# A change to a kernel

A Trainium2 kernel in raw Bass. Each change is traced through the code before it is run; then its result is given, and at the end why.

## The inputs

From the reference program:

~~~python
D_MODEL = 1024
BATCH = 1
SEQ = 256
DEPTH = 1
RET_HEADS = 8
RET_DK = 64
RET_DV = 128
RET_CHUNK = 128
ROPE_BASE = 10000.0
SB_HEADS = 8
SB_DH = 64
SB_BLOCK = 128
PEER_HEADS = 8
N_KEYS = 128
N_EXPERTS = N_KEYS * N_KEYS
PEER_TOPK = 16
PEER_DKEY = 256
PEER_CHUNK = 128
EPS = 1e-6
RET_QK = RET_HEADS * RET_DK
RET_V = RET_HEADS * RET_DV
SB_W = SB_HEADS * SB_DH
IN_SIZES = (RET_QK, RET_QK, RET_V, RET_V, SB_W, SB_W, SB_W, D_MODEL, D_MODEL)
IN_WIDTH = sum(IN_SIZES)
DEPTH_2 = 2
CHUNK = 64
N_MIXERS = 2
N_A_LAYERS = (DEPTH_2 + 1) // 2
N_B_LAYERS = DEPTH_2 // 2
SGU_CHUNK = 2 * CHUNK
SGU_HALF = D_MODEL
SGU_GROUPS = 16
SGU_GROUP_DIM = SGU_HALF // SGU_GROUPS
RWKV_HEAD_DIM = 64
RWKV_HEADS = D_MODEL // RWKV_HEAD_DIM
DECAY_LORA = 64
AAA_LORA = 64
GATE_LORA = 160
GN_EPS = 64e-5
N_SHIFT_MIX = 6
FFN_DIM = 2816
CONV_WIDTH = 3
RMS_EPS = 1e-6
_drawn_inputs = setup_inputs
def setup_inputs(seed=0):
    out = dict(first_inputs(seed))
    for name, value in second_inputs(seed + 1).items():
        if name != "x":
            out[name + "_2"] = value
    return out
def setup_inputs(seed=0):
    import zlib
    import numpy as np
    out = dict(_drawn_inputs(seed))
    spreads = {}
    factors = {'ret_k_norm': 2.995,
     'ret_group_norm': 2.78,
     'sb_q_norm': 3.978,
     'sb_k_norm': 4.257,
     'sgu_b_in_2': 3.666,
     'sgu_g_v_2': 5.213,
     'rwkv_w1_2': 8.0,
     'rwkv_w2_2': 8.0,
     'rwkv_a0_2': 3.331,
     'rwkv_a1_2': 8.0,
     'rwkv_a2_2': 8.0,
     'rwkv_k_k_2': 3.266,
     'rwkv_ln_w_2': 3.01,
     'rwkv_ln_b_2': 7.784,
     'ffn_conv_b_2': 3.216}
    for name, (base, spread) in spreads.items():
        noise = np.random.default_rng([zlib.crc32(name.encode()), seed]).standard_normal(out[name].shape)
        drawn = base * np.exp(spread * noise) if base else spread * noise
        out[name] = __import__('jax').numpy.asarray(drawn.astype(out[name].dtype))
    for name, factor in factors.items():
        out[name] = (out[name] * factor).astype(out[name].dtype)
    return out
~~~

## The kernel

This version passes the check below. Parts that the changes do not touch are left out, as marked.

~~~python
import numpy as np
import concourse.bass as bass
from concourse import mybir
P = 128
D = 1024
KT = D // P
SEQ = 256
TC = SEQ // P
HEADS = 8
DK = 64
DV = 128
N_KEYS = 128
TOPK = 16
SLOTS = HEADS * TOPK
F = 2816
FBLOCKS = F // 256
RCH = 64
NRC = SEQ // RCH
PAIRS = 8
# ... lines 20 to 34 left out
CONST_AT = {}
# ... lines 36 to 62 left out
SPLIT_UNITS = [n for n in range(N_UNITS) if n not in WHOLE_UNITS]
HOST_ORDER = ("WIN", "BRET", "BSB", "WOUT", "WQ", "SV", "SU", "WS", "SOUT", "R", "K", "LORA1", "LORA2", "V", "GATE1", "GATE2", "WO")
IN_RING = {}
# ... lines 66 to 68 left out
SLOT_OF = [n % RAW_SLOTS if n < UNIT_AT["LORA1"] else (n - UNIT_AT["LORA1"]) % RAW_SLOTS for n in range(N_UNITS)]
BEFORE = [max([m for m in range(n) if SLOT_OF[m] == SLOT_OF[n]], default=None) for n in range(N_UNITS)]
N_WIN = 13
ROWS_RING = 8
# ... lines 73 to 76 left out
        self.at = {}
# ... lines 78 to 82 left out
        while self.next in self.held:
# ... lines 84 to 87 left out
        self.at[name] = (b, self.uses[b], self.fills[b])
        self.uses[b] += 1
        return self.at[name]
class Steps:
    def __init__(self, eng, sem):
        self.eng, self.sem, self.n = eng, sem, 0
    def mark(self, ins):
        ins.then_inc(self.sem, 1)
        self.n += 1
    def sync(self):
        self.eng.wait_ge(self.sem, self.n)
# ... lines 99 to 101 left out
def build(nc, d_x, d_const, d_param, d_rows, d_ring, d_k12, d_u, d_v, d_up, d_down, d_brow, d_final, d_out, upto=99):
    plan = BankPlan()
    sems = {}
    def S(name):
        if name not in sems:
            sems[name] = nc.alloc_semaphore(name)
        return sems[name]
    base = (nc.sbuf_base + 31) // 32 * 32
    total = (nc.sbuf_base + nc.sbuf_bytes_remaining - base) // 4
    def view(name, at, shape, dt=F32):
        return nc.alloc_sbuf_tensor_at(name, [P] + list(shape), dt, offset=base + 4 * at)
    at = 0
    def keep(name, shape, dt=F32):
        nonlocal at
# ... lines 116 to 118 left out
        t = view(name, at, shape, dt)
        at += n
# ... lines 121 to 123 left out
    K12_AT = at
# ... lines 125 to 127 left out
    XN_AT = at - TC * D
    XT = keep("XT", [KT, SEQ])
    XT_AT = at - KT * SEQ
    QK_GAIN_AT = at
    qk_gain = keep("qk_gain", [4, DK])
    stat = keep("stat", [512])
    EXTRA_AT = at
    at += 1536
    RING_AT = at
# ... lines 137 to 147 left out
    def C(name):
        a, w = CONST_AT[name]
        return const[:, a:a + w]
# ... lines 151 to 155 left out
    ident = C("ident")
    decay = C("decay").rearrange("p (h i) -> p h i", h=HEADS)
    cos, sin = (C(n).rearrange("p (c f) -> p c f", c=TC) for n in ("cos", "sin"))
# ... lines 159 to 171 left out
    assert a + 2048 <= total
# ... lines 173 to 181 left out
    oh = view("oh", a, [2, SLOTS, TOPK])
    a += 4096
    sc = view("sc", a, [TC, 16, N_KEYS])
    a += 4096
    cand = view("cand", a, [TC, HEADS, TOPK, TOPK])
    a += 4096
    top_v = view("top_v", a, [TC, 16, TOPK])
    a += 512
    top_i = view("top_i", a, [TC, 16, TOPK], U32)
    a += 512
    best = view("best", a, [TC, HEADS, TOPK])
    a += 256
    pos = view("pos", a, [TC, SLOTS], U32)
    a += 256
    pos12 = view("pos12", a, [2, TC, SLOTS], U32)
    a += 512
    pos12f = view("pos12f", a, [2, TC, SLOTS])
    a += 512
    pick = view("pick", a, [3, TC, SLOTS])
# ... lines 201 to 207 stand in the diff
    rows_at = [U_AT + D * i for i in range(ROWS_RING - 1)] + [EXTRA_AT]
    assert U_AT + D * (ROWS_RING - 1) <= total
    rows_raw = [view(f"rows_raw{i}", w, [D]) for i, w in enumerate(rows_at)]
    rows_lo = [view(f"rows_lo{i}", w, [D], F32R) for i, w in enumerate(rows_at)]
    rows_hi = [view(f"rows_hi{i}", XN_AT + D * i, [D], F32R) for i in range(2)]
    rows_hi_f = [t[:, :].bitcast(F32) for t in rows_hi]
# ... lines 214 to 220 stand in the diff
    pickT = [view("keys1T", QK_GAIN_AT, [SEQ]), keys2_weightT[:, 0, :], keys2_weightT[:, 1, :]]
    ROWS_AT = CONST_AT["cos"][0]
    MASKS_AT = CONST_AT["up_to"][0]
    onehot1 = view("onehot1", ROWS_AT, [4, N_KEYS])
# ... lines 225 to 231 stand in the diff
    b_v = view("b_v", BROW_AT, [D])
    b_s = view("b_s", BROW_AT + 1024, [8, P])
    ln_w = view("ln_w", BROW_AT + 2048, [PAIRS, DK])
    ln_b = view("ln_b", BROW_AT + 2560, [PAIRS, DK])
    uT = view("uT", ARENA_AT, [KT, SEQ])
# ... lines 237 to 247 left out
    xf_lo, xf_hi = x_lo, xu_hi
# ... lines 249 to 251 left out
    assert first_slots == [[2, 3], [0, 1]]
# ... lines 253 to 304 left out
    assert COMPACT_AT + 3 * P <= MASKS_AT
    ident_c = view("ident_c", CONST_AT["iota"][0], [DK])
# ... lines 307 to 325 left out
    PS = [nc.alloc_psum_tensor(f"bank{b}", [P, 512], F32) for b in range(8)]
# ... lines 327 to 340 left out
    def wait_drained(eng, name):
        b, k, _ = plan.at[name]
        eng.wait_ge(drained[b], k + 1)
    def drain(name, ins):
        ins.then_inc(drained[plan.at[name][0]], 1)
# ... lines 346 to 377 left out
    def bc(ap, shape):
        return ap.to_broadcast([P] + list(shape))
    with nc.Block() as block:
        @block.tensor
        def _(pe):
# ... lines 383 to 388 left out
            def full(name, ins):
                ins.then_inc(filled[plan.at[name][0]], 1)
# ... lines 391 to 393 left out
            def parts(n, kt):
                h = SPLIT_UNITS.index(n)
                hi, lo = (w[:, :].rearrange("p (k n) -> p k n", k=kt) for w in (hi_tile(h), unit_lo[SLOT_OF[n]]))
                return hi, lo, lambda: pe.wait_ge(S("unit_hi_ready"), h + 1), lambda: pe.wait_ge(S("unit_lo_ready"), h + 1)
# ... lines 398 to 414 left out
            def rows_first(name, n, x_hi_, x_lo_, i, groups):
# ... lines 416 to 418 left out
                for g, group in enumerate(groups):
                    units = [parts(n + half, 4) for half in group]
                    for c in range(TC):
                        if c and g == 0 and i:
                            transposes_of_tokens(i, c)
                        for half, (hi, _, wait_hi, _) in zip(group, units):
# ... lines 425 to 438 left out
                for half, (_, lo, _, wait_lo) in lows:
# ... lines 440 to 451 left out
            def rows(name, n, j, x_hi_, x_lo_, halves=2, arrived=None, tokens_last=False, between=None):
                outs = [fill((name, j, c)) for c in range(TC)]
                for half in range(halves):
                    hi, lo, wait_hi, wait_lo = parts(n + half, 4)
# ... lines 456 to 491 left out
            def cols(name, n, b, x_hi_, x_lo_, arrived=None):
                hi, lo, wait_hi, wait_lo = parts(n, KT)
# ... lines 494 to 564 left out
            def stick_sums(half):
                pe.wait_ge(S("softplus_ready"), half + 1)
                for h in range(4):
                    o = fill(("cum", 4 * half + h))
                    mm(o[:, 0:256], C("from_on"), SP[:, h, 0:256], start=True, stop=False)
                    mm(o[:, 128:256], C("ones"), SP[:, h, 256:384], start=False, stop=True)
                    full(("cum", 4 * half + h), mm(o[:, 256:384], C("from_on"), SP[:, h, 256:384], start=True, stop=True))
# ... lines 572 to 597 left out
            for j in range(N_WIN):
# ... lines 599 to 611 left out
                if 8 <= j <= 11:
                    ret_values(2 * j - 16)
                    ret_values(2 * j - 15)
                    plan.hold([("ry", h) for h in range(max(0, 2 * j - 18), 2 * j - 14)])
                if j == N_WIN - 1:
                    plan.hold([("proj", j, c) for c in range(TC)])
# ... lines 618 to 620 left out
                if 8 <= j <= 11:
                    plan.hold([("ry", 2 * j - 16), ("ry", 2 * j - 15)])
# ... lines 623 to 634 left out
            plan.hold([])
# ... lines 636 to 646 left out
            first_cols("pq", UNIT_AT["WQ"], xu_hi, x_lo, 1)
            for b in range(2, 8):
                cols("pq", UNIT_AT["WQ"] + b, b, xu_hi, x_lo)
            pe.wait_ge(S("k12_loaded"), 16)
            plan.next = 0
            for g in range(4):
                for b in (2 * g, 2 * g + 1):
                    wait_drained(pe, ("pq", b))
                for c in range(TC):
                    o = fill(("ps", c, g))
                    for j in range(4):
# ... lines 658 to 664 stand in the diff
                else:
                    pe.wait_ge(S("hidden_used"), t - 3)
# ... lines 667 to 680 stand in the diff
                    hidden(i * ROWS_RING + q, q, first)
            hidden_round(0, True)
            with pe.Fori(1, PICK_ROUND) as i:
                hidden_round(i)
            plan.next = 4
            for c in range(TC):
                pe.wait_ge(S("pick_ready"), c + 1)
                o = fill(("pk", c))
                for j in range(3):
                    t = nc.tensor.transpose(o[:, j * P:(j + 1) * P], pick[:, j, c, :], ident)
                full(("pk", c), t)
            for i in range(PICK_ROUND, HALF_ROUND):
                hidden_round(i)
            def gate_group(group, q):
                pe.wait_ge(S("onehots_ready"), group + 1)
                for j in range(4):
                    t = mm(PS[6 + q % 2][:, j * N_KEYS:(j + 1) * N_KEYS], onehot2[:, j, :], onehot1[:, j, :], start=True, stop=True)
                t.then_inc(S("gates_filled"), 1)
            for b in (6, 7):
# ... lines 700 to 710 stand in the diff
                return
            out_bank = lambda c, h: PS[4 + 2 * c + h][:, :]
            half_rows = lambda w, h: w[:, h * 512:(h + 1) * 512]
            tokens = lambda w, c: w[:, c * P:(c + 1) * P]
            whole_tile = [(c, h) for c in range(TC) for h in range(2)]
            def output(t, q, places=whole_tile, first=False, last=False):
                pe.wait_ge(S("a_hi_ready"), t + 1)
                for c, h in places:
                    mm(out_bank(c, h), tokens(a_hi[q % 2], c), half_rows(rows_hi[q % 2], h), start=first, stop=False, skip_group_check=True)
                pe.wait_ge(S("a_lo_ready"), t + 1)
                for c, h in places:
                    mm(out_bank(c, h), tokens(a_lo[q % 2], c), half_rows(rows_hi[q % 2], h), start=False, stop=False, skip_group_check=True)
                pe.wait_ge(S("v_lo_ready"), t + 1)
                for c, h in places:
                    m = mm(out_bank(c, h), tokens(a_hi[q % 2], c), half_rows(rows_lo[q], h), start=False, stop=last, skip_group_check=True)
# ... lines 726 to 728 left out
            pe.wait_ge(S("gates_applied"), GROUPS)
# ... lines 730 to 741 left out
            plan.next = 0
# ... lines 743 to 767 left out
            def cols_by_parts(name, n, b, x_hi_, x_lo_, hi_arrived, lo_arrived):
                hi, lo, wait_hi, wait_lo = parts(n, KT)
# ... lines 770 to 773 left out
                for k in range(KT):
                    hi_arrived(k)
                    for m in range(2):
                        mm(out_(m), tile(hi, k, m), x_hi_[:, k, :], start=k == 0 and m == 0, stop=False, skip_group_check=True)
                wait_lo()
                for k in range(KT):
                    for m in range(2):
                        mm(out_(m), tile(lo, k, m), x_hi_[:, k, :], start=False, stop=False, skip_group_check=True)
                for k in range(KT):
                    lo_arrived(k)
                    for m in range(2):
                        t = mm(out_(m), tile(hi, k, m), x_lo_[:, k, :], start=False, stop=k == KT - 1, skip_group_check=True)
                full((name, b), t)
                release_when_filled(n, (name, b))
            def feed_forward(l):
                plan.held = {0, 1, 2, 3} | {plan.at[("wo2" if l else "so", 1, c)][0] for c in range(TC)}
                transposes_of_norm(3 + 2 * l)
                plan.held = set()
                turned = {plan.at[("xt", 3 + 2 * l, b)][0] for b in range(4)}
                for b in set(range(8)) - turned:
                    pe.wait_ge(drained[b], plan.uses[b])
# ... lines 795 to 814 left out
                def up(n, s, before):
                    for v in range(2):
                        pe.wait_ge(S(f"up_hi{v}_ready"), n + (base_ + 1))
                        for m in range(2):
                            j = 2 * v + m
                            o = PS[j]
                            pe.wait_ge(S("up_used"), before * 4 + (4 * base_ + j + 1))
                            tile = lambda w, k: w[s][v][:, k, m * P:(m + 1) * P]
                            lo = up_lo[l]
# ... lines 824 to 1093 left out
            def out_rows(j, c):
                o = fill(("wo2", j, c))
                for half in range(2):
                    n = UNIT_AT["WO"] + 2 * j + half
                    hi, lo, wait_hi, wait_lo = parts(n, 4)
# ... lines 1099 to 1127 left out
        def _(sp):
            def load(n, free=False):
                if BEFORE[n] is not None and not free:
                    wait_released(sp, BEFORE[n])
                raw, src = unit_raw[SLOT_OF[n]], d_ring[IN_RING[n]]
                if n == UNIT_AT["LORA1"]:
                    for i in range(2):
                        sp.dma_start(lora1[:, 0, :, i, :], src[:, 512 * i:512 * i + 512].rearrange("p (k n) -> p k n", k=KT)).then_inc(raw_loaded[SLOT_OF[n]], 16)
                elif n == UNIT_AT["LORA2"]:
                    for i in range(2):
                        sp.dma_start(raw[DK * i:DK * i + DK, 0:D], src[0:DK, D * i:D * i + D]).then_inc(raw_loaded[SLOT_OF[n]], 16)
                else:
                    sp.dma_start(raw[:, :], src).then_inc(raw_loaded[SLOT_OF[n]], 16)
# ... lines 1141 to 1156 left out
            if upto >= 3:
# ... lines 1158 to 1162 left out
                with sp.Fori(1, N_KEYS // ROWS_RING) as i:
                    for q in range(ROWS_RING):
                        sp.wait_ge(S("hidden_filled"), i * ROWS_RING + (q + 1 - ROWS_RING))
                        sp.dma_start(rows_raw[q][:, :], d_u[i * ROWS_RING + q]).then_inc(S(f"u{q}_loaded"), 16)
            if upto >= 4:
                for q in range(ROWS_RING):
                    sp.wait_ge(S("hidden_filled"), N_KEYS - ROWS_RING + q + 1)
# ... lines 1170 to 1177 left out
                for n in range(RAW_SLOTS):
                    if upto >= 5 and n == 0:
                        sp.wait_ge(S("gates_applied"), GROUPS)
                        sp.dma_start(const[:, MASKS_AT:], d_const[:, MASKS_AT:]).then_inc(S("masks_loaded"), 16)
                    if upto >= 5:
                        sp.wait_ge(S("rows_used"), HALF_TILES)
# ... lines 1184 to 1193 left out
            def feed_loads(l):
# ... lines 1195 to 1204 left out
                before = UNIT_AT["WO" if l else "SOUT"]
# ... lines 1206 to 1208 left out
                wait_released(sp, before)
# ... lines 1210 to 1224 left out
            if upto >= 7:
# ... lines 1226 to 1237 left out
                for c in range(NRC):
                    for par in range(2):
                        src = vtok[RCH * (c % 2):RCH * (c % 2) + RCH, c // 2, :].rearrange("p (m q v) -> p m q v", m=PAIRS, q=2)[:, :, par, :]
                        sp.dma_start(vst[RCH * par:RCH * par + RCH, c, :, :], src).then_inc(S("vst_loaded"), 16)
# ... lines 1242 to 1265 left out
        def _(act):
# ... lines 1267 to 1290 left out
            def norm_split(i, gain, banks=range(4)):
                hi = xu_hi if i in (1, 3, 5) else x_hi
# ... lines 1293 to 1298 left out
            def units_ahead(last):
                while made[0] <= last:
# ... lines 1301 to 1308 left out
                    A(hi_tile(h)[:, :], unit_raw[SLOT_OF[n]][:, :], ACT.Copy).then_inc(S("unit_hi_ready"), 1)
            def copy(name, dst):
                o = wait_filled(act, name)
                drain(name, A(dst, o[:, :], ACT.Copy))
# ... lines 1313 to 1316 left out
            A(unit_hi[0][:, 0:1024], unit_raw[0][:, 0:1024], ACT.Copy).then_inc(S("first_half_hi_ready"), 1)
            wait_loaded(act, 0)
            A(unit_hi[0][:, 1024:], unit_raw[0][:, 1024:], ACT.Copy).then_inc(S("unit_hi_ready"), 1)
# ... lines 1320 to 1328 left out
            def rows_squared(p):
                for n in range(2):
                    h = 2 * p + n
                    act.wait_ge(S("ret_centred"), h + 1)
                    o = PS[plan.at[("ry", h)][0]]
# ... lines 1334 to 1341 left out
            for j in range(N_WIN):
# ... lines 1343 to 1380 left out
                if j in (8, 10):
                    act.wait_ge(S("minus_abs_ready"), (j - 6) // 2)
                    step(A(SP[:, :, :], SP[:, :, :], ACT.Exp))
                    A(SP[:, :, :], SP[:, :, :], ACT.Ln, bias=C("ones")[:, 0:1]).then_inc(S("ln_ready"), 1)
# ... lines 1385 to 1404 left out
            for b in range(8):
                units_ahead(min(UNIT_AT["WQ"] + 3 + b, UNIT_AT["SV"] - 1))
                if b % 2:
                    copy(("pq", b), qT[:, 2 * b:2 * b + 2, :])
            for g in range(4):
# ... lines 1410 to 1435 stand in the diff
            for c in range(TC):
# ... lines 1437 to 1453 stand in the diff
            half_round(HALF_ROUND, True)
            with act.Fori(HALF_ROUND + 1, N_KEYS // ROWS_RING) as i:
                half_round(i)
            hidden_lo_part(N_KEYS - 2, ROWS_RING - 2)
            hidden_gelu_of_sum(N_KEYS - 2, ROWS_RING - 2)
            hidden_lo_part(N_KEYS - 1, ROWS_RING - 1)
            if upto < 4:
                return
            def output_round(i, first=False):
                for q in range(ROWS_RING):
# ... lines 1464 to 1467 left out
                    A(rows_hi[q % 2][:, :], rows_raw[q][:, :], ACT.Copy).then_inc(S("v_hi_ready"), 1)
                    if first and q == 0:
                        act.wait_ge(S("gates_applied"), GROUPS)
                        act.wait_ge(S("hidden_filled"), N_KEYS)
                    A(a_hi[q % 2][:, :], table[:, t, :], ACT.Copy).then_inc(S("a_hi_ready"), 1)
                    if first and q == 0:
                        hidden_gelu_of_sum(N_KEYS - 1, ROWS_RING - 1)
                    if first and q == 2:
                        act.wait_ge(S("hidden_in_table"), N_KEYS - HALF_TILES)
# ... lines 1477 to 1488 left out
            for j in range(2):
                units_ahead(UNIT_AT["SV"] + 4 + 2 * j)
                for c in range(TC):
                    wait_drained(act, ("sv", j, c))
                    step.mark(A(vv[:, c, j * 512:(j + 1) * 512], vv[:, c, j * 512:(j + 1) * 512], ACT.Gelu))
# ... lines 1494 to 1505 left out
            for b in range(4):
# ... lines 1507 to 1509 left out
                A(y_hi[:, 2 * b:2 * b + 2, :], PS[plan.at[("sp", b)][0]][:, :], ACT.Copy).then_inc(S("y_hi_ready"), 1)
# ... lines 1511 to 1514 left out
            def feed_forward(l):
                base_ = FBLOCKS * l
                at_ = PARAM_AT[f"conv{l}"]
                before = (16 * 6 * l, 16 * 5 * l)
                def hi_up(n, s, turn, half=None):
                    for v in range(2) if half is None else (half,):
                        act.wait_ge(S(f"up{s}{v}_loaded"), turn + (before[s] + 16))
                        A(whole(up_hi[s][v]), whole(up_raw[l][s][v]), ACT.Copy).then_inc(S(f"up_hi{v}_ready"), 1)
                def hi_down(n, s, turn):
                    act.wait_ge(S(f"down{s}_loaded"), turn + (before[s] + 16))
                    A(whole(down_hi[s]), whole(down_raw[s]), ACT.Copy).then_inc(S("down_hi_ready"), 1)
                def block_(n, s, first):
                    if not first:
                        act.wait_ge(S("h_raw_ready"), n + (base_ - 1))
                    for j in range(4):
                        act.wait_ge(S("up_filled"), n * 4 + (4 * base_ + j + 1))
                        A(acc[:, s, j, :], PS[j][:, 0:SEQ], ACT.Copy).then_inc(S("tap2_ready"), 1)
                        act.wait_ge(S("z_added"), n * 4 + (4 * base_ + j + 1))
                        tap = lambda k: param[:, bass.ds(n * 16 + (at_ + 4 * j + k), 1)]
                        A(acc[:, s, j, :], PS[j][:, SEQ:], ACT.Identity, scale=tap(2), bias=tap(3)).then_inc(S("tap2_ready"), 1)
# ... lines 1535 to 1537 left out
                    A(whole(h_hi[s]), whole(h_raw[s]), ACT.Copy).then_inc(S("h_hi_ready"), 1)
# ... lines 1539 to 1569 left out
            for b in range(4):
                o = wait_filled(act, ("xt", 4, b))
                A(XT[:, 2 * b:2 * b + 2, :], o[:, :].rearrange("p (m t) -> p m t", m=2), ACT.Copy).then_inc(S("xt_copied"), 1)
            def mix_hi_of(name):
                _, x, _ = mixes[MIX.index(name)]
                for k in range(KT):
                    act.wait_ge(S("mix_ready"), KT * MIX.index(name) + k + 1)
                    A(splits[name][0][:, k, :], x[:, k, :], ACT.Copy, scale=col("norm_mix1", k)).then_inc(S("mx_hi_ready"), 1)
# ... lines 1578 to 1581 left out
            drain(("lora1",), A(lora[64:128, 0, :], o[64:128, 0:SEQ], ACT.Copy))
# ... lines 1583 to 1667 left out
            def bonus_sums(c):
                o = wait_filled(act, ("bo", c))
                drain(("bo", c), A(bonus[:, c, :], o[:, 0:PAIRS], ACT.Copy))
# ... lines 1671 to 1702 left out
            def yg_hi_of(th):
                for b in range(2):
                    act.wait_ge(S("yg_ready"), 2 * th + b + 1)
                    o = PS[plan.at[("yt", th, b)][0]]
                    A(yg_hi[:, 4 * b:4 * b + 4, th * P:(th + 1) * P], o[:, :].rearrange("p (j t) -> p j t", j=4), ACT.Copy).then_inc(S("yg_hi_ready"), 1)
# ... lines 1708 to 1717 left out
        def _(ve):
# ... lines 1719 to 1755 left out
            def lo_of(name, dst, hi, gain=None):
                o = wait_filled(ve, name)
                ve.wait_ge(S("turned_hi"), hi_made[name])
                for m in range(2):
                    src = o[:, m * SEQ:(m + 1) * SEQ]
# ... lines 1761 to 1766 left out
            def norm_split(i, gain, x_lo_):
                hi = xu_hi if i in (1, 3, 5) else x_hi
# ... lines 1769 to 1788 left out
            def head_norm(s):
# ... lines 1790 to 1796 left out
                x = [wait_filled(ve, ("proj", j, c))[:, :].rearrange("p (h d) -> p h d", h=HEADS) for c in range(TC)]
# ... lines 1798 to 1853 left out
            def stick_weights(half):
# ... lines 1855 to 1858 left out
                V.tensor_copy(stat[:, 480:481], C("ones")[:, 0:1]).then_inc(S("stick_log_ready"), 1)
# ... lines 1860 to 1862 left out
            def centred(p):
                sums = lambda h: stat[:, 384 + 2 * h:386 + 2 * h]
                rows_of = lambda h: wait_filled(ve, ("ry", h))[:, 0:SEQ].rearrange("p (c e) -> p c e", c=TC)
                for h in (2 * p, 2 * p + 1):
                    step.mark(V.tensor_reduce(sums(h), rows_of(h), AX, ALU.add))
                step.sync()
                for h in (2 * p, 2 * p + 1):
                    y = rows_of(h)
                    V.scalar_tensor_tensor(y, bc(sums(h).unsqueeze(2), [TC, DV]), -1.0 / DV, y, ALU.mult, ALU.add).then_inc(S("ret_centred"), 1)
# ... lines 1872 to 1932 left out
            if upto < 3:
                return
            norm_split(1, "norm_ffn", x_lo)
            for b in range(0, 8, 2):
                copy(("pq", b), qT[:, 2 * b:2 * b + 2, :].rearrange("p m t -> p (m t)"))
# ... lines 1938 to 1963 stand in the diff
                    for g in range(4):
                        wait_drained(ve, ("ps", n, g))
                step.mark(V.tensor_copy(index_bank, top_i[:, c, :, :]))
                step.mark(V.tensor_copy(first_iota, C("iota")[:, 0:TOPK]))
                v4 = top_v[:, c, :, :].rearrange("p (h j) k -> p h j k", j=2)
# ... lines 1969 to 1976 stand in the diff
                V.tensor_tensor(g4, best[:, c, :, :], bc(best[:, c, :, 0:1], [HEADS, TOPK]), ALU.subtract).then_inc(S("margin_ready"), 1)
                step(V.tensor_copy(pos12f[:, :, c, :], pos12[:, :, c, :]))
                i4 = index_bank.rearrange("p (h j) k -> p h j k", j=2)
                wait_filled(ve, ("ps", TC - 1, 3))
# ... lines 1981 to 2010 stand in the diff
                of = lambda j, q: pickT[j][:, bass.ds(n * 4 + q, 1)]
# ... lines 2012 to 2024 stand in the diff
                if first or second:
                    ve.wait_ge(S("hidden_used"), HALF_TILES)
                else:
                    ve.wait_ge(S("hidden_in_table"), n - 1)
                h = table[:, :, bass.ds(n * 4, 4)]
# ... lines 2030 to 2037 stand in the diff
            with ve.Fori(1, GROUPS // ROWS_RING - 1) as i:
                for q in range(ROWS_RING):
# ... lines 2040 to 2046 stand in the diff
                for q in range(ROWS_RING):
                    ve.wait_ge(S("v_hi_ready"), i * ROWS_RING + (q + 1))
                    V.tensor_tensor(rows_lo[q][:, :], rows_raw[q][:, :], rows_hi_f[q % 2], ALU.subtract).then_inc(S("v_lo_ready"), 1)
            def add_open_banks(sem, turn, ready, count):
                def add(c, h):
# ... lines 2052 to 2054 left out
                    V.tensor_tensor(x, PS[4 + 2 * c + h][:, :], x, ALU.add).then_inc(S(sem), 1)
# ... lines 2056 to 2068 left out
            V.tensor_tensor(ws[:, :, :], unit_raw[SLOT_OF[UNIT_AT["WS"]]][:, :].rearrange("p (g t) -> p g t", g=16), bc(C("up_to").unsqueeze(1), [16, P]), ALU.mult).then_inc(S("ws_ready"), 1)
# ... lines 2070 to 2077 left out
            def y_lo_of(b):
                ve.wait_ge(S("y_hi_ready"), b + 1)
                drain(("sp", b), V.tensor_tensor(y_lo[:, 2 * b:2 * b + 2, :], PS[plan.at[("sp", b)][0]][:, :],
                                                 y_hi[:, 2 * b:2 * b + 2, :].bitcast(F32), ALU.subtract))
            for b in range(4):
                o = wait_filled(ve, ("sp", b))
                for m in range(2):
                    n = 2 * b + m
                    y = o[:, m * SEQ:(m + 1) * SEQ].rearrange("p (c t) -> p c t", c=TC)
                    step.mark(V.scalar_tensor_tensor(y, y, col("g_v", n), bc(b_s[:, n, :].unsqueeze(1), [TC, P]), ALU.mult, ALU.add))
# ... lines 2088 to 2096 left out
            def feed_forward(l):
# ... lines 2098 to 2102 left out
                def block_(n, s, first):
                    tap = lambda j, k: param[:, bass.ds(n * 16 + (at_ + 4 * j + k), 1)]
                    for j in range(4):
                        z = PS[j][:, SEQ:]
# ... lines 2107 to 2156 left out
            def mix_lo_of(name):
                hi, lo = splits[name]
                _, x, _ = mixes[MIX.index(name)]
                for k in range(KT):
                    ve.wait_ge(S("mx_hi_ready"), KT * SPLIT.index(name) + k + 1)
                    V.scalar_tensor_tensor(lo[:, k, :], x[:, k, :], col("norm_mix1", k), hi[:, k, :].bitcast(F32), ALU.mult, ALU.subtract).then_inc(S("mx_lo_ready"), 1)
# ... lines 2163 to 2171 left out
            flat = lambda t: t[:, :, :].rearrange("p m t -> p (m t)")
            V.tensor_tensor_scan(flat(clT), starts[:, :], flat(sgT), 0.0, ALU.mult, ALU.add).then_inc(S("cl_ready"), 1)
            wait_filled(ve, ("k", 3))
            mixed("V")
            for b in range(4):
                ve.wait_ge(S("mix_ready"), KT * len(mixes))
                drain(("xt", 4, b), V.tensor_copy(stat[:, 482 + b:483 + b], C("ones")[:, 0:1]))
# ... lines 2179 to 2200 left out
            V.tensor_copy(stat[:, 481:482], C("ones")[:, 0:1]).then_inc(S("chunks_ready"), 1)
# ... lines 2202 to 2206 left out
            def step_state(c):
                o = eight(wait_filled(ve, ("ds", c)))
                step(V.tensor_tensor(o, o, st[c % 2][:, :, :], ALU.add))
                drain(("ds", c), V.tensor_tensor(st[(c + 1) % 2][:, :, :], o, bc(dec_end[:, :, c:c + 1], [PAIRS, DK]), ALU.mult))
# ... lines 2211 to 2228 left out
            def masked(c, name, dst, mask):
                o = wait_filled(ve, (name, c))
                drain((name, c), V.tensor_tensor(dst[:, :, :], eight(o), bc(mask[:, :].unsqueeze(1), [PAIRS, DK]), ALU.mult))
# ... lines 2232 to 2319 left out
            drain(("y_", c), V.tensor_tensor(ys[:, c, :, :], o, bc(each(64, c).unsqueeze(2), [PAIRS, DK]), ALU.subtract))
# ... lines 2321 to 2333 left out
        def _(g):
# ... lines 2335 to 2347 left out
            def unit_lo_piece(n, i, pieces):
                w = slice(i * UNIT_W // pieces, (i + 1) * UNIT_W // pieces)
                hi = hi_tile(SPLIT_UNITS.index(n))[:, w].bitcast(F32)
# ... lines 2351 to 2362 left out
            def hidden_into_table(m, groups):
                g.wait_ge(S("hidden_used"), m + (HALF_TILES + 1))
# ... lines 2365 to 2382 left out
            def activations_lo(i, q):
                g.wait_ge(S("a_hi_ready"), i * ROWS_RING + (q + 1))
                nc.gpsimd.tensor_tensor(a_lo[q % 2][:, :], table[:, i * ROWS_RING + q, :], a_hi_f[q % 2], ALU.subtract).then_inc(S("a_lo_ready"), 1)
# ... lines 2386 to 2437 left out
            TT(lora1[:, 1, :, :, :], lora1[:, 0, :, :, :], bc(lora_mix.unsqueeze(3), [KT, 2, DK]), ALU.mult).then_inc(S("lora1_scaled"), 1)
            g.wait_ge(S("lora1_scaled"), 1)
            TT(lora1[:, 0, :, :, :], lora1[:, 0, :, :, :], bc(gain.unsqueeze(2).unsqueeze(3), [KT, 2, DK]), ALU.mult).then_inc(S("lora1_scaled"), 1)
            nc.gpsimd.memset(lora[:, 3, :], 0.0).then_inc(S("lora_zeroed"), 1)
            g.wait_ge(S("masks_loaded"), 16)
            for dst, name in compact:
                nc.gpsimd.tensor_tensor(dst, C(name)[:, 0:DK], C(name)[:, DK:P], ALU.add).then_inc(S("compact_ready"), 1)
# ... lines 2445 to 2467 left out
            def first_sum(c):
                for b in range(2):
                    wait_drained(g, ("x", c, b))
                TT(m_inv[c][:, :, :], rb_x[c][:, :, 1, :], bc(ident_c[:, :].unsqueeze(1), [PAIRS, DK]), ALU.add).then_inc(S("r1_ready"), 1)
# ... lines 2472 to 2482 left out
def _constants():
    out = np.zeros((P, CONST_W), np.float32)
    def put(name, a):
        at, w = CONST_AT[name]
# ... lines 2487 to 2511 left out
def _layout(inputs):
    f = {k: np.asarray(v) for k, v in inputs.items()}
    z = np.float32
    def tiles(w, width=512):
# ... lines 2516 to 2523 left out
    for unit, n, at in ((lora1, "rwkv_w1_2", 0), (lora1, "rwkv_a1_2", 512), (gate1, "rwkv_g1_2", 0)):
# ... lines 2525 to 2553 left out
    wide = lambda a: np.broadcast_to(a.reshape(1, -1), (P, a.size))
# ... lines 2555 to 2576 left out
~~~

## The check

Each version is built for the chip and then run in the instruction-level simulator with its race detector on. The run must end, and the outputs must be finite and agree with the reference within bounds. A version can fail by a data race, a semaphore race, a deadlock, NaN or inf, wrong values, a read of memory that it has not written, or a refusal by the build. The simulator fills memory that was never written with NaN and refuses most reads of bytes that still belong to an earlier tile.

## Change 1, to the kernel above

~~~diff
--- before.py
+++ after.py
@@ -201,7 +201,8 @@
     a += 768
     HALF_TILES = N_KEYS // 2
     HALF_ROUND = HALF_TILES // ROWS_RING
-    EXP_ROUND, PICK_ROUND = 5, 6
+    EXP_ROUND, PICK_ROUND = 6, 7
+    SUM_PERIOD, OP_COST = 2320, 130
     table = view("table", RING_AT, [N_KEYS, SEQ])
     U_AT = RING_AT + N_KEYS * SEQ
     assert RING_AT + HALF_TILES * SEQ == ARENA_AT and a <= U_AT
@@ -214,7 +215,8 @@
     x_lo_hi = view("x_lo_hi", DECAY_AT, [2, XT_AT - DECAY_AT], F32R)
     x_lo, xu_hi = (x_lo_hi[:, n, 0:KT * SEQ].rearrange("p (k t) -> p k t", k=KT) for n in range(2))
     x_both = lambda k: x_lo_hi[:, :, k * SEQ:(k + 1) * SEQ]
-    hidden_lo = view("hidden_lo", K12_AT, [SEQ])
+    hidden_lo = [view(f"hidden_lo{n}", (K12_AT, a, a + SEQ, a + 2 * SEQ)[n], [SEQ]) for n in range(4)]
+    assert a + 3 * SEQ <= U_AT
     hidden_act = view("hidden_act", U_AT + D * (ROWS_RING - 1), [SEQ])
     assert U_AT + D * (ROWS_RING - 1) + SEQ <= total
     keys2_weightT = view("keys2_weightT", EXTRA_AT + D, [2, SEQ])
@@ -225,7 +227,7 @@
     onehot2 = view("onehot2", ROWS_AT + 4 * N_KEYS, [4, N_KEYS])
     assert ROWS_AT + 2 * 4 * N_KEYS <= CONST_W
     GROUPS = SEQ // 4
-    assert GROUPS == HALF_TILES and HALF_ROUND == PICK_ROUND + 2 == EXP_ROUND + 3
+    assert GROUPS == HALF_TILES and HALF_ROUND == PICK_ROUND + 1 == EXP_ROUND + 2
     a_hi = [view(f"a_hi{i}", XT_AT + SEQ * i, [SEQ], F32R) for i in range(2)]
     a_hi_f = [t[:, :].bitcast(F32) for t in a_hi]
     a_lo = [view(f"a_lo{i}", XT_AT + 512 + SEQ * i, [SEQ], F32R) for i in range(2)]
@@ -658,7 +660,7 @@
                         m = 4 * g + j
                         t = mm(o[:, j * P:(j + 1) * P], qT[:, m, c * P:(c + 1) * P], k12[:, m % 2, :], start=True, stop=True)
                     full(("ps", c, g), t)
-            def hidden(t, q, first, wide=False):
+            def hidden(t, q, first):
                 o = PS[q % 4]
                 if first and q < 4:
                     pe.wait_ge(drained[q], plan.uses[q])
@@ -667,14 +669,10 @@
                 pe.wait_ge(S("u_hi_ready"), t + 1)
                 hi, lo = (w.rearrange("p (k e) -> p k e", k=KT) for w in (rows_hi[q % 2][:, :], rows_lo[q][:, :]))
                 for k in range(KT):
-                    if wide:
-                        mm(o[:, :], hi[:, k, :], x_both(k), start=k == 0, stop=False, skip_group_check=True)
-                    else:
-                        mm(o[:, SEQ:], hi[:, k, :], xu_hi[:, k, :], start=k == 0, stop=False)
-                        mm(o[:, SEQ:], hi[:, k, :], x_lo[:, k, :], start=False, stop=False)
+                    mm(o[:, :], hi[:, k, :], x_both(k), start=k == 0, stop=False, skip_group_check=True)
                 pe.wait_ge(S("u_lo_ready"), t + 1)
                 for k in range(KT):
-                    m = mm(o[:, SEQ:], lo[:, k, :], xu_hi[:, k, :], start=False, stop=k == KT - 1, skip_group_check=wide)
+                    m = mm(o[:, SEQ:], lo[:, k, :], xu_hi[:, k, :], start=False, stop=k == KT - 1, skip_group_check=True)
                 m.then_inc(S("hidden_filled"), 1)
             def hidden_round(i, first=False):
                 for q in range(ROWS_RING):
@@ -700,11 +698,11 @@
                 pe.wait_ge(drained[b], plan.uses[b])
             for q in range(ROWS_RING):
                 gate_group(q, q)
-                hidden(HALF_TILES + q, q, False, wide=True)
+                hidden(HALF_TILES + q, q, False)
             with pe.Fori(HALF_ROUND + 1, N_KEYS // ROWS_RING) as i:
                 for q in range(ROWS_RING):
                     gate_group(i * ROWS_RING + (q - HALF_TILES), q)
-                    hidden(i * ROWS_RING + q, q, False, wide=True)
+                    hidden(i * ROWS_RING + q, q, False)
             for c in range(TC):
                 wait_drained(pe, ("pk", c))
             if upto < 4:
@@ -1410,26 +1408,30 @@
                 for c in range(TC):
                     copy(("ps", c, g), sc[:, c, 4 * g:4 * g + 4, :])
             def hidden_gelu(t, q):
+                act.wait_ge(S("hidden_added"), t + 1)
+                A(table[:, t, :], PS[q % 4][:, SEQ:], ACT.Gelu_apprx_tanh).then_inc(S("hidden_used"), 1)
+            def hidden_lo_part(t, q, buffers=1):
                 act.wait_ge(S("hidden_filled"), t + 1)
-                A(table[:, t, :], PS[q % 4][:, SEQ:], ACT.Gelu_apprx_tanh).then_inc(S("hidden_used"), 1)
-            def hidden_lo_part(t, q):
-                act.wait_ge(S("hidden_filled"), t + 1)
-                A(hidden_lo[:, :], PS[q % 4][:, 0:SEQ], ACT.Copy).then_inc(S("hidden_lo_ready"), 1)
+                act.wait_ge(S("hidden_added"), t - (buffers - 1))
+                A(hidden_lo[q % buffers][:, :], PS[q % 4][:, 0:SEQ], ACT.Copy).then_inc(S("hidden_lo_ready"), 1)
             def hidden_gelu_of_sum(t, q, first=False):
-                act.wait_ge(S("hidden_added"), t - (HALF_TILES - 1))
+                act.wait_ge(S("hidden_added"), t + 1)
                 if not first:
                     act.wait_ge(S("hidden_in_table"), t - HALF_TILES)
                 A(hidden_act[:, :], PS[q % 4][:, SEQ:], ACT.Gelu_apprx_tanh).then_inc(S("hidden_used"), 1)
-            def hidden_round(i, first=False):
+            def hidden_round(i, first=False, buffers=4):
                 for q in range(ROWS_RING):
                     t = i * ROWS_RING + q
-                    early = first and q < 2
-                    if not early:
+                    if not (first and q < 2):
                         act.wait_ge(S("hidden_filled"), t - 1)
+                        if first and q < 5:
+                            A(hidden_lo[q - 2][:, :], PS[q - 2][:, 0:SEQ], ACT.Copy).then_inc(S("hidden_lo_ready"), 1)
+                        else:
+                            hidden_lo_part(t - 2, (q - 2) % ROWS_RING, buffers)
                     act.wait_ge(S(f"u{q}_loaded"), i * 16 + 16)
                     A(rows_hi[q % 2][:, :], rows_raw[q][:, :], ACT.Copy).then_inc(S("u_hi_ready"), 1)
-                    if not early:
-                        hidden_gelu(t - 2, (q - 2) % ROWS_RING)
+                    if not (first and q < 3):
+                        hidden_gelu(t - 3, (q - 3) % ROWS_RING)
             hidden_round(0, True)
             with act.Fori(1, EXP_ROUND) as i:
                 hidden_round(i)
@@ -1437,17 +1439,18 @@
                 act.wait_ge(S("margin_ready"), c + 1)
                 A(pick[:, 2, c, :], pick[:, 2, c, :], ACT.Exp).then_inc(S("margin_exp"), 1)
             with act.Fori(EXP_ROUND, HALF_ROUND) as i:
-                hidden_round(i)
+                hidden_round(i, buffers=1)
             def half_round(i, first=False):
                 for q in range(ROWS_RING):
                     t = i * ROWS_RING + q
-                    narrow = first and q < 2
+                    before = first and q < 2
                     act.wait_ge(S("hidden_filled"), t - 1)
-                    if not narrow:
-                        hidden_lo_part(t - 2, (q - 2) % ROWS_RING)
+                    hidden_lo_part(t - 2, (q - 2) % ROWS_RING)
                     act.wait_ge(S(f"u{q}_loaded"), i * 16 + 16)
                     A(rows_hi[q % 2][:, :], rows_raw[q][:, :], ACT.Copy).then_inc(S("u_hi_ready"), 1)
-                    if narrow:
+                    if before:
+                        if q == 0:
+                            hidden_gelu(t - 3, (q - 3) % ROWS_RING)
                         hidden_gelu(t - 2, (q - 2) % ROWS_RING)
                     else:
                         hidden_gelu_of_sum(t - 2, (q - 2) % ROWS_RING, first and q == 2)
@@ -1938,26 +1941,48 @@
             index_bank = PS[7][:, 0:16 * TOPK].rearrange("p (m k) -> p m k", m=16)
             first_iota = PS[6][:, 0:TOPK]
             first_scores = PS[6][:, P:2 * P].rearrange("p (h k) -> p h k", h=HEADS)
-            def top16(n, src, val, idx):
+            sums_done, spent = [0], [-3000]
+            def hidden_sum(t, buffer=0):
+                ve.wait_ge(S("hidden_lo_ready"), t + 1)
+                o = PS[t % 4][:, SEQ:]
+                V.tensor_tensor(o, o, hidden_lo[buffer][:, :], ALU.add).then_inc(S("hidden_added"), 1)
+            def next_sum():
+                t = sums_done[0]
+                sums_done[0] += 1
+                hidden_sum(t, t % 4 if t < EXP_ROUND * ROWS_RING - 2 else 0)
+            def sums_beside(columns):
+                spent[0] += columns + OP_COST
+                while spent[0] >= SUM_PERIOD:
+                    spent[0] -= SUM_PERIOD
+                    next_sum()
+            def sums_before(t):
+                while sums_done[0] < t:
+                    next_sum()
+            def top16(n, width, src, val, idx):
                 for m in range(n):
                     step.mark(V.max(val(m)[:, 0:8], src(m)))
+                    sums_beside(width)
                 step.sync()
                 for m in range(n):
                     step.mark(V.max_index(idx(m)[:, 0:8], val(m)[:, 0:8], src(m)))
+                    sums_beside(width)
                 step.sync()
                 for m in range(n):
                     step.mark(V.match_replace(src(m), val(m)[:, 0:8], src(m), KNOCKED_OUT))
+                    sums_beside(width)
                 step.sync()
                 for m in range(n):
                     step.mark(V.max(val(m)[:, 8:16], src(m)))
+                    sums_beside(width)
                 step.sync()
                 for m in range(n):
                     step.mark(V.max_index(idx(m)[:, 8:16], val(m)[:, 8:16], src(m)))
+                    sums_beside(width)
                 step.sync()
             for c in range(TC):
                 for g in range(4):
                     wait_drained(ve, ("ps", c, g))
-                top16(16, lambda m: sc[:, c, m, :], lambda m: top_v[:, c, m, :], lambda m: top_i[:, c, m, :])
+                top16(16, N_KEYS, lambda m: sc[:, c, m, :], lambda m: top_v[:, c, m, :], lambda m: top_i[:, c, m, :])
                 if c:
                     step.sync()
                 for n in range(TC):
@@ -1969,8 +1994,9 @@
                 step(V.tensor_copy(first_scores, v4[:, :, 0, :]))
                 step(V.tensor_tensor(cand[:, c, :, :, :], bc(first_scores.unsqueeze(3), [HEADS, TOPK, TOPK]),
                                      bc(v4[:, :, 1, :].unsqueeze(2), [HEADS, TOPK, TOPK]), ALU.add))
+                sums_beside(2048 + 700)
                 flat = lambda h: cand[:, c, h, :, :].rearrange("p a b -> p (a b)")
-                top16(HEADS, flat, lambda h: best[:, c, h, :], lambda h: pos[:, c, h * TOPK:(h + 1) * TOPK])
+                top16(HEADS, TOPK * TOPK, flat, lambda h: best[:, c, h, :], lambda h: pos[:, c, h * TOPK:(h + 1) * TOPK])
                 step.mark(V.tensor_scalar(pos12[:, 0, c, :], pos[:, c, :], 4, None, ALU.logical_shift_right))
                 step(V.tensor_scalar(pos12[:, 1, c, :], pos[:, c, :], TOPK - 1, None, ALU.bitwise_and))
                 g4 = pick[:, 2, c, :].rearrange("p (h k) -> p h k", h=HEADS)
@@ -1981,30 +2007,43 @@
                 for j in range(2):
                     step.mark(V.tensor_tensor(oh[:, j, :, :], bc(pos12f[:, j, c, :].unsqueeze(2), [SLOTS, TOPK]),
                                               bc(first_iota.unsqueeze(1), [SLOTS, TOPK]), ALU.is_equal))
+                    sums_beside(2048 + (1 - j) * 900)
                 step.sync()
                 for j in range(2):
                     o4 = oh[:, j, :, :].rearrange("p (h k) a -> p h k a", h=HEADS)
                     step.mark(V.tensor_tensor(o4, o4, bc(i4[:, :, j, :].unsqueeze(2), [HEADS, TOPK, TOPK]), ALU.mult))
+                    sums_beside(2048)
                 step.sync()
                 for j in range(2):
                     step.mark(V.tensor_reduce(pick[:, j, c, :], oh[:, j, :, :], AX, ALU.add))
+                    sums_beside(2048)
                 step.sync()
+            ones_bank = PS[6]
+            step(V.tensor_copy(ones_bank[:, :], bc(C("ones")[:, 0:1], [512])))
+            wait_drained(ve, ("ps", TC - 1, 3))
+            def ones_into_table(start, stop):
+                for n in range(start, stop, 4):
+                    step.mark(V.tensor_copy(table[:, n:n + 4, :].rearrange("p (a b) t -> p a (b t)", a=2), bc(ones_bank[:, :].unsqueeze(1), [2, 512])))
+                    sums_beside(1024)
+            ones_into_table(HALF_TILES, N_KEYS - 8)
+            step.sync()
+            sums_before(EXP_ROUND * ROWS_RING)
             for c in range(TC):
                 g4 = pick[:, 2, c, :].rearrange("p (h k) -> p h k", h=HEADS)
                 ve.wait_ge(S("margin_exp"), c + 1)
                 step(V.tensor_reduce(stat[:, 448:456], g4, AX, ALU.add))
                 step(V.reciprocal(stat[:, 464:472], stat[:, 448:456]))
                 V.tensor_tensor(g4, g4, bc(stat[:, 464:472].unsqueeze(2), [HEADS, TOPK]), ALU.mult).then_inc(S("pick_ready"), 1)
+            sums_before(PICK_ROUND * ROWS_RING)
             for c in range(TC):
                 o = wait_filled(ve, ("pk", c))
                 for j in range(2):
                     step.mark(V.tensor_copy(pickT[j][:, c * P:(c + 1) * P], o[:, j * P:(j + 1) * P]))
                 drain(("pk", c), V.tensor_copy(pickT[2][:, c * P:(c + 1) * P], o[:, 2 * P:3 * P]))
-            iota_bank, ones_bank = (PS[plan.at[("pk", c)][0]] for c in range(TC))
+            iota_bank = PS[plan.at[("pk", 0)][0]]
             step.sync()
             wait_drained(ve, ("pk", TC - 1))
-            step.mark(V.tensor_copy(iota_bank[:, 0:N_KEYS], C("iota")))
-            step(V.tensor_copy(ones_bank[:, :], bc(C("ones")[:, 0:1], [512])))
+            step(V.tensor_copy(iota_bank[:, 0:N_KEYS], C("iota")))
             def one_hots(n):
                 V.tensor_tensor(onehot1[:, :, :], bc(iota_bank[:, 0:N_KEYS].unsqueeze(1), [4, N_KEYS]),
                                 bc(pickT[0][:, bass.ds(n * 4, 4)].unsqueeze(2), [4, N_KEYS]), ALU.is_equal)
@@ -2012,13 +2051,13 @@
                 for q in range(4):
                     t = V.tensor_scalar(onehot2[:, q, :], iota_bank[:, 0:N_KEYS], of(1, q), of(2, q), ALU.is_equal, ALU.mult)
                 t.then_inc(S("onehots_ready"), 1)
-            def hidden_sum(m, q):
-                ve.wait_ge(S("hidden_lo_ready"), m + 1)
+            def hidden_sum_of(t, q):
+                ve.wait_ge(S("hidden_lo_ready"), t + 1)
                 o = PS[q % 4][:, SEQ:]
-                V.tensor_tensor(o, o, hidden_lo[:, :], ALU.add).then_inc(S("hidden_added"), 1)
+                V.tensor_tensor(o, o, hidden_lo[0][:, :], ALU.add).then_inc(S("hidden_added"), 1)
             def gates_into_table(n, q, first=False, second=False, last=False):
                 if not first:
-                    hidden_sum(n - 1, (q - 1) % ROWS_RING)
+                    hidden_sum_of(n + (HALF_TILES - 1), (q - 1) % ROWS_RING)
                 ve.wait_ge(S("gates_filled"), n + 1)
                 if not last:
                     one_hots(n + 1)
@@ -2030,8 +2069,8 @@
                 V.tensor_tensor(h, PS[6 + q % 2][:, :].rearrange("p (q n) -> p n q", q=4), h, ALU.mult).then_inc(S("gates_applied"), 1)
                 ve.wait_ge(S("gates_applied"), n + 1)
             one_hots(0)
-            for n in range(HALF_TILES, N_KEYS, 4):
-                step.mark(V.tensor_copy(table[:, n:n + 4, :].rearrange("p (a b) t -> p a (b t)", a=2), bc(ones_bank[:, :].unsqueeze(1), [2, 512])))
+            ones_into_table(N_KEYS - 8, N_KEYS)
+            sums_before(HALF_TILES)
             step.sync()
             for q in range(ROWS_RING):
                 gates_into_table(q, q, first=q == 0, second=q == 1)
@@ -2040,7 +2079,7 @@
                     gates_into_table(i * ROWS_RING + q, q)
             for q in range(ROWS_RING):
                 gates_into_table(GROUPS - ROWS_RING + q, q, last=q == ROWS_RING - 1)
-            hidden_sum(N_KEYS - HALF_TILES - 1, ROWS_RING - 1)
+            hidden_sum_of(N_KEYS - 1, ROWS_RING - 1)
             if upto < 4:
                 return
             with ve.Fori(0, N_KEYS // ROWS_RING) as i:
~~~

### Trace

1. Hunks in order.
   - Constants: `EXP_ROUND, PICK_ROUND = 6, 7`, plus `SUM_PERIOD, OP_COST`.
   - `hidden_lo` becomes four [256] buffers, at K12_AT, a, a+256 and a+512.
   - The assert becomes `HALF_ROUND == PICK_ROUND + 1 == EXP_ROUND + 2`.
   - TensorE: every `hidden` is wide, 512 columns in banks 0-3.
   - ScalarE: lo copies start at tile 0, gelu trails by three tiles, and `half_round` gets a new seam.
   - VectorE: `hidden_sum` is interleaved in the top-16 work; `ones_bank` becomes PS[6]; ones for rows 64..119 move earlier; `sums_before` calls appear; `hidden_added` now counts from tile 0.

2. Constants. HALF_ROUND = 64/8 = 8; 8 == 7+1 == 6+2. TensorE's `Fori(1, PICK_ROUND)` covers tiles 8..55, then come the pk transposes, then `range(7, 8)` gives tiles 56..63. ScalarE covers 8..47, Exp, then 48..63.

3. Space. Do the new buffers overlap live data? From `oh` to the end of `pick`: 3·4096 + 512+512+256+256+512+512+768 = 15616 words. `RING_AT + HALF_TILES*SEQ == ARENA_AT` and U_AT = ARENA_AT + 16384. If `oh` begins at ARENA_AT (that line is left out), then a + 768 = U_AT exactly, 0 bytes spare, and the assert accepts equality. Buffers 1..3 are then table rows 125..127, pick is rows 118..120 by a first estimate.
   Correction: pick starts at 14848 = row 64+58 = 122, so it holds rows 122..124, and pos12f at 14336 holds rows 120..121.

4. Do early ones destroy anything live? `ones_into_table(HALF_TILES, N_KEYS - 8)` writes rows 64..119, words 0..14336: oh, sc, cand, top_v, top_i, best, pos, pos12. The last reader is the `tensor_reduce` of `oh` on VectorE, followed by `step.sync()`. The indices had gone to PS[7]. pick, still needed for Exp and the transposes, lies above. Rows 120..127 are written after `wait_filled(ve, ("pk", c))` for both c, so TensorE has read pick.
   Buffers 1..3 were last read by sum 45. VectorE has since waited for `hidden_lo_ready` 56, and ScalarE raised that only after waiting for `hidden_added` 55. Ordered.

5. Buffer 0 at K12_AT: k12 is two rows of 128, read by the score matmuls. ScalarE writes it after `hidden_filled` 1, which TensorE raises later in program order; TensorE matmuls complete in order per the Trainium skill's TensorE page. Earlier holders of rows 125..127 are in left-out lines; the printed lines show no live user.

6. ScalarE round 0.
   - q=0,1: only rows_hi.
   - q=2: wait filled 1, copy tile 0 into buffer 0, no gelu.
   - q=3: tile 1 into buffer 1, gelu(0) at added 1. q=4: tile 2 into buffer 2, gelu(1).
   - q=5: `hidden_lo_part(3, 3, 4)` waits added 0, buffer 3, gelu(2).
   - q=6: tile 4 waits added 1, so buffer 0 has been summed.
   - q=7: tile 5, added 2, buffer 1.
   
   In the loop at t=8: tile 6, (0-2)%8 = 6, buffer 2, bank 2; gelu(5), bank 1. Indices match t%4.

7. Buffer choice at the switch. ScalarE's `buffers=1` starts at t=48, thus tile 46. VectorE uses `t % 4 if t < EXP_ROUND * ROWS_RING - 2`, which is t < 46. Same boundary. Tile 46 waits added 46, so tile 44's buffer 0 is free.

8. Bank reuse on banks 0-3. TensorE tile t waits `hidden_used` t-3, so tile t-4's gelu is finished; that gelu waits for its sum, and the sum for its lo copy. Every two-engine access to a bank is chained. The wide matmul with start at k=0 clears the bank and writes both halves; the lo·xu_hi term accumulates into SEQ:. The sum has one PSUM and one SBUF input, legal. The first four tiles still wait for `drained`.

9. Progress: ScalarE at iteration t needs tile t-2 filled and the sum of t-3; TensorE tile t needs gelu t-4, issued at iteration t-1. No cycle inside this pair, provided VectorE reaches its sums.

10. Could VectorE demand a tile beyond the Exp point before raising `margin_ready`? Charges per c: 80·258 = 20640; cand 2878; 40·386 = 15440; total 38958 before the margin. Afterwards 3078 + 5·2178 = 13968, so 52926 per c. At margin of c=1: 52926 + 38958 - 3000 = 88884, /2320 = 38 sums, needing tiles 0..37. ScalarE copies through tile 45 before Exp. Safe. Conversely, ScalarE's gelu(44) before Exp needs 45 sums; after the c loop 102852/2320 = 44, then the ones loop brings 119008/2320 = 51. The margins are raised already, so ScalarE waits only for sums VectorE will issue.

11. Sums 46..50 are asked for in the ones loop. Sum 46 needs ScalarE at t=48, past Exp, whose `margin_ready` 2 has been raised. Tile 46's copy needs added 46, VectorE's preceding sum. `sums_before(48)` does nothing further. Then margin_exp, then pick_ready, then `sums_before(56)`: sum 55 needs ScalarE at t=57, filled 56, exactly TensorE's last tile before the pk transposes. TensorE does not need later sums to pass `pick_ready`. No deadlock.

12. PS[6]. Its ones are written after first_iota and first_scores have been read (synced) and all ps drains were waited for. pk takes banks 4 and 5. Suspicion: `one_hots(0)` raises onehots_ready before `ones_into_table(N_KEYS - 8, N_KEYS)` reads PS[6], and `gate_group(0)` writes PS[6]. Can TensorE get there first? It must first issue hidden(63), which waits `hidden_used` 60, thus sum 59. At the two late ones copies, 2·1154 plus a remainder below 2320 allows at most one sum from `sums_beside`. The counter had 51 sums from 119008, remainder 688; 688+2308 = 2996, one sum: tile 56. Sums 57..63 come from `sums_before(HALF_TILES)`, after both copies. VectorE is strict FIFO by the PSUM page, so sum 59's completion follows the reads of PS[6], and the chain hidden_added, hidden_used, hidden(63) precedes the gate matmul. Ordered, though through a long path.

13. Seam at 64. ScalarE t=64: lo 62, gelu(61) in bank 5%4 = 1, gelu(62) at added 63. t=65: lo 63, gelu(63) at added 64. t=66: lo 64 waits added 64; `hidden_gelu_of_sum(64)` waits added 65, produced by `hidden_sum_of(1 + 63, 0)`. VectorE's `sums_before(64)` needs lo 63 at t=65, filled 64, and TensorE has issued 63 without needing a gate. Then gates 0 waits gates_filled 1 and `hidden_used` 64; all reachable. Last: `hidden_sum_of(127, 7)` matches ScalarE's tail lo of 127 and gelu at added 128.

14. Weighing. Every count agrees, no wait is circular, and each buffer reuse is chained. The riskiest access is the late ones read of PS[6] after `one_hots(0)`; `pe.wait_ge(S("hidden_used"), t - 3)` at tile 63 closes it, since sum 59 follows the copies. The residual doubt is the left-out arena start and earlier users of rows 125..127. Forecast: it passes.

Verdict before the run: it passes the check (chance of passing: 80 in 100).

### Result

The version passed the check. It also gave the right result on a Trainium2 chip.

## Why change 1 passed

A near version read memory that it had not written, or went out of bounds:

~~~text
RuntimeError: Attempt to read data for sbuf tensor pick_97 (id: 54) accessed memory that's potentially conflicting with
  - table_98 (line 112, 
~~~

From that version to this one:

~~~diff
--- before.py
+++ after.py
@@ -2022,9 +2022,9 @@
             step(V.tensor_copy(ones_bank[:, :], bc(C("ones")[:, 0:1], [512])))
             wait_drained(ve, ("ps", TC - 1, 3))
-            for n in range(HALF_TILES, N_KEYS, 4):
-                if n == N_KEYS - 4:
-                    sums_before(EXP_ROUND * ROWS_RING)
-                step.mark(V.tensor_copy(table[:, n:n + 4, :].rearrange("p (a b) t -> p a (b t)", a=2), bc(ones_bank[:, :].unsqueeze(1), [2, 512])))
-                sums_beside(1024)
+            def ones_into_table(start, stop):
+                for n in range(start, stop, 4):
+                    step.mark(V.tensor_copy(table[:, n:n + 4, :].rearrange("p (a b) t -> p a (b t)", a=2), bc(ones_bank[:, :].unsqueeze(1), [2, 512])))
+                    sums_beside(1024)
+            ones_into_table(HALF_TILES, N_KEYS - 8)
             step.sync()
             sums_before(EXP_ROUND * ROWS_RING)
@@ -2070,5 +2070,7 @@
                 ve.wait_ge(S("gates_applied"), n + 1)
             one_hots(0)
+            ones_into_table(N_KEYS - 8, N_KEYS)
             sums_before(HALF_TILES)
+            step.sync()
             for q in range(ROWS_RING):
                 gates_into_table(q, q, first=q == 0, second=q == 1)
~~~

`table` and `pick` share SBUF words. From `oh` to the end of `pick` the views take 15616 words, and `pick` begins 14848 words after `oh`. If `oh` starts at ARENA_AT (that line is left out), `pick` fills table rows 122 to 124 exactly. The message confirms that `pick` and `table` conflict, though not the rows.

The near version's loop ran `for n in range(HALF_TILES, N_KEYS, 4)` before `margin_exp` was waited for, so on that layout its writes at n = 120 and 124 put ones over `pick`. Its later readers were the normalising `tensor_reduce`, the multiply and the transposes into the pk banks, and perhaps ScalarE's Exp. The message does not say which read was refused. Its guard at `n == N_KEYS - 4` came after rows 120 to 123 had been written.

This version stops at `ones_into_table(HALF_TILES, N_KEYS - 8)`, the end of row 119. It writes rows 120 to 127 only after `wait_filled(ve, ("pk", c))` for both c, when TensorE has read `pick`. The added `step.sync()` then holds `gates_into_table` behind those writes. The rule, from the code and the message: bytes may pass to a new view only after the last read of the data that the old view holds there. The kernel before the change wrote all the ones after `one_hots(0)`, also past both pk waits.

The trace in hindsight. Step 4 decided it: the early loop ends at row 119, and the rest follows the pk waits. Step 3's "rows 118..120 by a first estimate" is false; 14848 / 256 = 58, so `pick` starts at row 122, as that step itself corrects. Recounted and right: 38 sums at the second margin, 44 after the loop over c, 51 after the early ones, and one more in the two late copies. Step 14 ranks PS[6] as riskiest, while the near version failed on `pick`, which step 4 had closed. Steps 3 and 5 rested on left-out lines for the arena start and for earlier users of rows 125 to 127; the pass settles that no fault arose there.

To carry over. When a fill of a large table is moved earlier in a kernel that lays views over the same SBUF words, convert each overlaid view to table rows and check that its last read, on every engine, is waited for before the fill reaches those rows.
